# A change to a kernel

A Trainium2 kernel in raw Bass. Each change is traced through the code before it is run; then its result is given, and at the end why.

## The inputs

From the reference program:

~~~python
D_MODEL = 1024
BATCH = 1
SEQ = 1024
DEPTH = 1
N_MEM = 256
GDN_HEADS = 4
GDN_HEAD_DIM = 128
GDN_CONV = 4
GDN_CHUNK = 64
SWA_HEADS = 8
SWA_HEAD_DIM = 64
DILATED_BRANCHES = ((128, 1), (512, 4), (2048, 16))
SWA_BLOCK = 128
MEM_HEADS = 4
MEM_HEAD_DIM = D_MODEL // MEM_HEADS
D_FF = 2816
EPS = 1e-6
GDN_W = GDN_HEADS * GDN_HEAD_DIM
SWA_W = SWA_HEADS * SWA_HEAD_DIM
MIX_W = GDN_W + SWA_W
IN_SIZES = (GDN_W, GDN_W, GDN_W, GDN_W, GDN_HEADS, GDN_HEADS, SWA_W, SWA_W, SWA_W)
IN_COLS = sum(IN_SIZES)
IN_SPLITS = tuple(int(c) for c in np.cumsum(IN_SIZES)[:-1])
kernel_name = "hybrid_gdn_dilated_alibi_macaron_sandwich"
_drawn_inputs = setup_inputs
def setup_inputs(seed: int = 0) -> dict:
    key = jax.random.key(seed)
    ks = iter(jax.random.split(key, 40))
    nrm = lambda shape, fan_in: jax.random.normal(next(ks), shape, jnp.float32) * (fan_in ** -0.5)
    gain = lambda n: 1.0 + 0.05 * jax.random.normal(next(ks), (DEPTH, n), jnp.float32)
    x = jax.random.normal(next(ks), (BATCH, SEQ, D_MODEL), jnp.float32)
    mem = jax.random.normal(next(ks), (BATCH, N_MEM, D_MODEL), jnp.float32)
    a_log = jnp.log(jax.random.uniform(next(ks), (DEPTH, GDN_HEADS), jnp.float32, 1.0, 16.0))
    dt = jnp.exp(jax.random.uniform(next(ks), (DEPTH, GDN_HEADS), jnp.float32,
                                    np.log(1e-3), np.log(1e-1)))
    dt_bias = dt + jnp.log(-jnp.expm1(-dt))
    return {
        "x": x,
        "mem": mem,
        "ffn1_pre_g": gain(D_MODEL),
        "ffn1_w_gate": nrm((DEPTH, D_MODEL, D_FF), D_MODEL),
        "ffn1_w_up": nrm((DEPTH, D_MODEL, D_FF), D_MODEL),
        "ffn1_w_down": nrm((DEPTH, D_FF, D_MODEL), D_FF),
        "ffn1_post_g": gain(D_MODEL),
        "mix_pre_g": gain(D_MODEL),
        "w_in": nrm((DEPTH, D_MODEL, IN_COLS), D_MODEL),
        "gdn_conv_w": nrm((DEPTH, GDN_CONV, 3 * GDN_W), GDN_CONV),
        "gdn_a_log": a_log,
        "gdn_dt_bias": dt_bias,
        "gdn_norm_g": gain(GDN_HEAD_DIM),
        "w_out": nrm((DEPTH, MIX_W, D_MODEL), MIX_W),
        "mix_post_g": gain(D_MODEL),
        "mem_pre_g": gain(D_MODEL),
        "mem_kv_g": gain(D_MODEL),
        "mem_wq": nrm((DEPTH, D_MODEL, D_MODEL), D_MODEL),
        "mem_wk": nrm((DEPTH, D_MODEL, D_MODEL), D_MODEL),
        "mem_wv": nrm((DEPTH, D_MODEL, D_MODEL), D_MODEL),
        "mem_wo": nrm((DEPTH, D_MODEL, D_MODEL), D_MODEL),
        "mem_post_g": gain(D_MODEL),
        "ffn2_pre_g": gain(D_MODEL),
        "ffn2_w_gate": nrm((DEPTH, D_MODEL, D_FF), D_MODEL),
        "ffn2_w_up": nrm((DEPTH, D_MODEL, D_FF), D_MODEL),
        "ffn2_w_down": nrm((DEPTH, D_FF, D_MODEL), D_FF),
        "ffn2_post_g": gain(D_MODEL),
    }
def setup_inputs(seed=0):
    import zlib
    import numpy as np
    out = dict(_drawn_inputs(seed))
    spreads = {}
    factors = {'ffn2_pre_g': 2.937, 'ffn2_post_g': 4.208}
    for name, (base, spread) in spreads.items():
        noise = np.random.default_rng([zlib.crc32(name.encode()), seed]).standard_normal(out[name].shape)
        drawn = base * np.exp(spread * noise) if base else spread * noise
        out[name] = __import__('jax').numpy.asarray(drawn.astype(out[name].dtype))
    for name, factor in factors.items():
        out[name] = (out[name] * factor).astype(out[name].dtype)
    return out
~~~

## The kernel

This version passes the check below. Parts that the changes do not touch are left out, as marked.

~~~python
from contextlib import ExitStack
import math
import concourse.bass as bass
from concourse import mybir
F32 = mybir.dt.float32
F32R = mybir.dt.float32r
I32 = mybir.dt.int32
ACT = mybir.ActivationFunctionType
ALU = mybir.AluOpType
AXX = mybir.AxisListType.X
P = 128
D = 1024
S = 1024
NMEM = 256
KT = D // P
TOK = 512
HALVES = S // TOK
# ... lines 18 to 23 stand in the diff
GW = GH * GD
AB0 = 4 * GW
# ... lines 26 to 34 left out
def up_parts(nb):
    return [("c", 2 * nb, 1, "ad")]
def dn_parts(c):
    return [("r", CH[c] // 2, TT, "adad" if c == 0 else "dddd")] * 2
N_FF = F0[-1] + CH[-1]
PAIRS = N_FF // 2
WIDE_PARTS = [("w", PAIRS, TT, "adad")]
# ... lines 42 to 47 left out
def ffn_stages(f, h, c0, c1):
    for c in range(c0, c1):
# ... lines 50 to 56 stand in the diff
STAGES += list(ffn_stages(1, 0, 0, 2))
STAGES += [("out1", ROW_PARTS), ("up102a", up_parts(4)), ("q1", [("c", KT, 1, "ad")]), ("up102b", up_parts(2)),
           ("dn102", dn_parts(2)), ("o1", ROW_PARTS), ("up103", up_parts(CH[3])), ("dn103", dn_parts(3))]
STAGES += list(ffn_stages(1, 1, 0, 4))
START = {}
DONE = []
# ... lines 63 to 70 left out
        START[name] = len(DONE)
        for kind, n, tiles, engines in parts:
# ... lines 73 to 115 left out
PRE_GAIN = (4, 0, 0, 1, 1, 2, 3, 2, 3)
POST_GAIN = ("ffn1_post_g", "ffn1_post_g", "mix_post_g", "mem_post_g", "mix_post_g", "mem_post_g",
# ... lines 118 to 129 stand in the diff
N_CONST = 7 + 3 * (1 + len(LEVELS))
N_SMALL = 10
UNITS = AH * TT
# ... lines 133 to 148 stand in the diff
    t = [("idle", 0, 0), ("ab", 0, 0), ("ab", 1, 0), ("idle", 0, 0), ("idle", 0, 0), ("ab", 2, 0)]
    for l in range(TT):
        if h and l == 2:
            t += [("idle", 0, 0)] * 2
# ... lines 153 to 171 left out
def hybrid_layer(nc, t):
    ctx = ExitStack()
    with ctx:
        cursor = [16512]
        def at(name, shape, off, dt=F32):
            return nc.alloc_sbuf_tensor_at(name, shape, dt, offset=off)
# ... lines 178 to 186 left out
        K = 1024
        sm = small("sm", [P, 28, 16])
        assert cursor[0] <= 18432
        XB = 18432
# ... lines 191 to 193 left out
        HA = WL + 12 * K
        HC = HA + 32 * K
        OT = HC + 32 * K
        CZ = OT + 16 * K
# ... lines 198 to 205 left out
        km_ring = at("km_ring", [P, 2, 2, NMEM], XB + 12 * K)
        k_asis = at("k_asis", [P, 2, 2, TOK], XB, F32R)
        q_asis = at("q_asis", [P, 2, 2, TOK], XB + 8 * K, F32R)
        w_raw = at("w_raw", [P, RING, D], WR)
        w_hi = at("w_hi", [P, RING, D], WH, F32R)
# ... lines 211 to 216 stand in the diff
        sg = at("sg", [P, 2, TOK], HC + 24 * K)
        prod = at("prod", [P, 2, TOK], HC + 28 * K)
        res_hc = at("res_hc", [P, TT, D], HC)
        x_half1 = at("x_half1", [P, TT, D], HC)
        act_out = at("act_out", [P, 2, 2, TOK], HC + 16 * K, F32R)
        act_in = at("act_in", [P, 4, 2, 2, TOK], HC, F32R)
        combo = [(at("s1_hi", [P, TT, TOK], HC, F32R), at("s1_lo", [P, TT, TOK], HC + 8 * K, F32R)),
# ... lines 224 to 231 stand in the diff
        part = at("part", [P, 4, TOK], HC + 24 * K)
        oT = at("oT", [P, TT, D], OT)
        res_cz = at("res_cz", [P, TT, D], CZ)
        memx = at("memx", [P, TT, D], CZ)
        km_made = at("km_made", [P, KT, NMEM], OT)
# ... lines 237 to 243 left out
        stage_of = (at("stage0", [P, 8, TOK], OT), at("stage1", [P, 8, TOK], AR))
        qm = (at("qm0", [P, KT, TOK], OT), at("qm1", [P, KT, TOK], CZ))
        km_all = at("km1", [P, KT, NMEM], CZ + 16 * K)
        lc = at("lc", [P, 4, BW], CZ)
# ... lines 248 to 253 stand in the diff
        junk_c = at("junk_c", [P, D], HC + 4 * K)
        ident = small("ident", [P, P])
# ... lines 256 to 259 left out
        g_pre = small("g_pre", [P, 5, KT])
# ... lines 261 to 282 left out
        km_dram = scratch("km_dram", (P, KT, NMEM))
        vm_dram = scratch("vm_dram", (2, P, 2, D), F32R)
        bias_dram = scratch("bias_dram", (AH, P, BW))
        stat_dram = scratch("stat_dram", (AH // 2, 2, TOK, 4))
        RES = (oT, oT, res_hc, oT, res_cz, res_cz, oT, res_cz)
# ... lines 288 to 297 stand in the diff
        def norm_steps(r, q):
            nt = PRE_TILES[q] if q is not None else TT
            steps = [REST] * LEAD.get(q, 0)
# ... lines 301 to 309 left out
        act_stored = [sem("act_stored0"), sem("act_stored1")]
        act_landed = [sem("act_landed0"), sem("act_landed1")]
        whole_ok = sem("whole_ok")
        summed_ok = sem("summed_ok")
        combo_hi = sem("combo_hi")
        combo_lo = sem("combo_lo")
        st_landed = sem("st_landed")
        st_sums = sem("st_sums")
        st_hi = sem("st_hi")
# ... lines 319 to 329 left out
        w_lo_ok = sem("w_lo_ok")
        pe_done = sem("pe_done")
        acc_act = sem("acc_act")
        acc_dve = sem("acc_dve")
        act_hi_ok = sem("act_hi_ok")
        act_lo_ok = sem("act_lo_ok")
# ... lines 336 to 342 left out
        pre_lo = sem("pre_lo")
# ... lines 344 to 352 left out
        kv_made = sem("kv_made")
# ... lines 354 to 438 left out
        def st_source(q):
            t, i = q // 7, q % 7
            return (st_block(t, 0, 0), st_t[:, 0, :], st_t[:, 1, :], st_block(t, 0, 1),
                    st_block(t, 1, 0), st_block(t, 1, 1), st_block(t, 0, 1))[i]
        def st_moving(i, k):
# ... lines 444 to 447 left out
            hi, lo = combo[{1: 0, 2: 1, 4: 2, 5: 3}[i]]
# ... lines 449 to 452 left out
        def by_act(tile, what):
            return 5 * tile + ("p1", "p5", "u2", "gate0", "gate1").index(what) + 1
# ... lines 455 to 461 stand in the diff
        def qk_slot(h, n, part):
            return (stage_r, arena_r)[h][:, STAGING[h][2 * (n % 2) + part], :]
# ... lines 464 to 473 left out
        def _(sp):
            g = [0]
            def load(view, src):
                i = g[0]
                g[0] += 1
                if i >= RING:
                    sp.wait_ge(w_lo_ok, i - RING + 1)
                sp.dma_start(view(w_raw, i), src).then_inc(w_landed[i % RING], 16)
            def up(f, c, j0, j1):
                gate, upw = (t["ffn1_w_gate"], t["ffn1_w_up"]) if f == 0 else (t["ffn2_w_gate"], t["ffn2_w_up"])
                for j in range(j0, j1):
                    load(cview, wcols(gate, (F0[c] + j) * P))
                    load(cview, wcols(upw, (F0[c] + j) * P))
# ... lines 487 to 492 left out
            def act_store(h, tile, slot):
                sp.dma_start(act_dram[h][tile].bitcast(F32), act_out[:, slot].bitcast(F32)).then_inc(act_stored[slot], 16)
            def up_store(h, j, b):
                sp.wait_ge(act_lo_ok, b + 1)
                act_store(h, j, b % 2)
            def st_load(tile):
                slot = tile % 2
                if tile:
                    sp.wait_ge(st_landed, 32 * tile)
                for up_, w in enumerate((t["ffn1_w_gate"], t["ffn1_w_up"])):
                    sp.dma_start(st_raw[:, slot, up_, :].rearrange("p (k n) -> p k n", k=KT),
                                 wcols(w, (SJ0 + tile) * P)).then_inc(st_landed, 16)
            def st_store(tile):
                for h in range(HALVES):
                    sp.wait_ge(act_lo_ok, act_of(tile, h))
                    act_store(h, SJ0 + tile, h)
            n_act = [0]
            def act_load(h, j, user):
                m = n_act[0]
                n_act[0] += 1
                if user is not None:
                    sp.wait_ge(pe_done, DONE[user])
                if m >= 2:
                    sp.wait_ge(act_landed[m % 2], 32 * (m // 2))
                for k in range(2):
                    sp.dma_start(act_in[:, m % 4, k].bitcast(F32), act_dram[h][2 * j + k].bitcast(F32)).then_inc(act_landed[m % 2], 16)
# ... lines 519 to 532 left out
            for k in range(2):
                sp.dma_start(memx[:, k, :], t["mem"][0][k * P:(k + 1) * P, :]).then_inc(mem_in[k], 16)
            load(cview, wcols(t["mem_wk"], 0))
            load(cview, wcols(t["mem_wk"], P))
# ... lines 537 to 553 stand in the diff
                st_store(tile - 2)
# ... lines 555 to 557 left out
            sp.wait_ge(st_lo, 7 * (NST - 1))
            wide_rows(0, 0)
            st_store(NST - 2)
            sp.wait_ge(st_lo, NQ)
            wide_rows(0, 1)
            sp.wait_ge(st_pe, NQ - 5)
            act_load(0, 0, None)
            act_load(0, 1, None)
            wide_rows(1, 0)
# ... lines 567 to 596 stand in the diff
                if m:
# ... lines 598 to 622 left out
        def _(pool):
# ... lines 624 to 628 left out
            def finish():
                if job[0] is not None:
                    for _ in job[0]:
                        pass
                job[0] = None
# ... lines 634 to 865 left out
            def chain(*jobs):
                for j in jobs:
                    yield from j
# ... lines 869 to 873 left out
            pool.dma_start(g_pre[:, 0, :], t["ffn1_pre_g"][0].rearrange("(k p) -> p k", p=P)).then_inc(gain_in[1], 16)
# ... lines 875 to 883 left out
            na, nd = EVC[BANK[START["vm"]] - 1]
            pool.wait_ge(acc_act, na)
            pool.wait_ge(acc_dve, nd)
            pool.dma_start(km_dram, km_made[:]).then_inc(kv_made, 16)
            for _ in norm(None, 2):
# ... lines 889 to 906 stand in the diff
                pass
# ... lines 908 to 929 left out
            pool.wait_ge(pe_done, DONE[START["gdn1"] - 1])
# ... lines 931 to 1003 left out
        def _(pe):
# ... lines 1005 to 1010 left out
            def finish():
                if job[0] is not None:
                    for _ in job[0]:
                        pass
                job[0] = None
            def chain(*jobs):
                for j in jobs:
                    yield from j
# ... lines 1019 to 1041 left out
            def cgran(op, sub, n=TOK, m=P):
                i = g[0]
                g[0] += 1
                xh, xl = op
                hi, lo = cview(w_hi, i), cview(w_lo, i)
                pe.wait_ge(w_lo_ok, i + 1)
                bank_free(BANK[i])
                out = A[BANK[i] % NBANK][0:m, 0:n]
                q, fresh[0] = fresh[0], None
                for k in range(KT):
                    if q is not None:
                        pe.wait_ge(pre_lo, q * KT + k + 1)
                    pe.matmul(out, hi[:, k, 0:m], xh[:, k, 0:n], start=(k == 0), stop=False)
                    pe.matmul(out, hi[:, k, 0:m], xl[:, k, 0:n], start=False, stop=False)
                    done = pe.matmul(out, lo[:, k, 0:m], xh[:, k, 0:n], start=False, stop=(k == KT - 1))
                    if k == KT - 1:
                        done.then_inc(pe_done, 1)
                    if k in KCUT[sub]:
                        tick()
            def rgroup(op, n, tiles, subs, act0=None, mix0=None):
                xh, xl = op
                for j in range(n):
# ... lines 1064 to 1066 left out
                    hi, lo = rview(w_hi, i), rview(w_lo, i)
# ... lines 1068 to 1072 left out
                    for tt in range(tiles):
# ... lines 1074 to 1077 left out
                        for k in range(2):
                            kk = 2 * j + k
# ... lines 1080 to 1082 left out
                        if j == n - 1 or tt == tiles - 1:
                            done.then_inc(pe_done, 1)
# ... lines 1085 to 1088 left out
            def up(op, nb, sub):
                for _ in range(2 * nb):
                    cgran(op, sub)
                blk[0] += nb
            def strassen():
                for n in range(3):
                    bank_free(BANK[LAST_UP] + 1 + n)
                for q in range(NQ):
                    tile, i = q // 7, q % 7
                    pe.wait_ge(st_lo, q + 1)
                    if q == 1:
                        pe.wait_ge(combo_lo, 4 * TT)
# ... lines 1101 to 1108 left out
                    elif i == 4:
                        pe.wait_ge(st_copied, by_act(tile, "u2"))
# ... lines 1111 to 1117 stand in the diff
                        xh, xl = st_moving(i, k)
                        pe.matmul(out, hi[:, ws], xh, start=(opens and k == 0), stop=False, skip_group_check=not opens)
                        pe.matmul(out, hi[:, ws], xl, start=False, stop=False, skip_group_check=not opens)
                        done = pe.matmul(out, lo[:, ws], xh, start=False, stop=(k == TT - 1), skip_group_check=not opens)
                    done.then_inc(st_pe, 1)
                blk[0] += 2 * NST
            def wide(sub):
                first = g[0]
                for j in range(PAIRS):
                    for ch in range(2):
                        i = g[0]
                        g[0] += 1
                        hi, lo = rview(w_hi, i), rview(w_lo, i)
                        pe.wait_ge(w_lo_ok, i + 1)
                        if ch == 0:
                            pe.wait_ge(act_landed[j % 2], 32 * (j // 2 + 1))
                        if j == 0 and ch == 0:
                            pe.wait_ge(st_added, by_dve(NST - 1, "up0"))
                            pe.wait_ge(st_copied, by_act(NST - 1, "gate1"))
                        for tt in range(TT):
                            out = (SB[tt] if ch else A[(BANK[i] + tt) % NBANK])[:]
                            ts = slice(tt * P, (tt + 1) * P)
                            for k in range(2):
                                kk = 2 * j + k
# ... lines 1142 to 1145 left out
                            if j == PAIRS - 1 or tt == TT - 1:
                                done.then_inc(pe_done, 1)
# ... lines 1148 to 1150 left out
            def long_rows(subs, n0):
                for j in range(PAIRS):
# ... lines 1153 to 1155 left out
                    hi, lo = rview(w_hi, i), rview(w_lo, i)
                    pe.wait_ge(w_lo_ok, i + 1)
                    pe.wait_ge(act_landed[m % 2], 32 * (m // 2 + 1))
                    for tt in range(TT):
# ... lines 1160 to 1163 left out
                        for k in range(2):
                            kk = 2 * j + k
# ... lines 1166 to 1169 left out
                        if j == PAIRS - 1 or tt == TT - 1:
                            done.then_inc(pe_done, 1)
# ... lines 1172 to 1192 left out
            def idle(n):
                for _ in range(n):
                    yield
            def norm_stats(r, q):
                yield from idle(norm_ticks(r, q))
            def norm(r, q):
                yield from norm_stats(r, q)
                if q is not None:
                    yield from norm_turn(q)
            def norm_turn(q):
                nt = PRE_TILES[q]
# ... lines 1204 to 1209 stand in the diff
                        pe.wait_ge(pre_lo, q * KT + k - 3)
                    for tt in range(nt):
                        tr = pe.transpose(PRE_BANKS[q][k % len(PRE_BANKS[q])][:, tt * P:(tt + 1) * P],
                                          XN[q][:, tt, k * P:(k + 1) * P], ident[:])
                    tr.then_inc(pre_tr, 1)
                    if k % 2:
                        yield
# ... lines 1217 to 1478 left out
            def ffn(f, op, c0, c1, sub, sub_dn=2):
                for c in range(c0, c1):
                    up(op, CH[c], sub)
                    dn(c, sub_dn)
            pe.wait_ge(mask_st, N_IDENT)
# ... lines 1484 to 1498 stand in the diff
            job[0] = bias_job()
# ... lines 1500 to 1506 stand in the diff
            pe.wait_ge(mask_st, N_CONST)
            job[0] = mixer(0)
            z_in(ha, 3)
            qk_in(ha, 3)
            kv_in(ha, 3)
# ... lines 1512 to 1570 left out
            for tt in range(TT):
# ... lines 1572 to 1574 left out
                for kk in range(4):
                    hi, lo = rview(w_hi, i + kk // 2)[:, kk % 2, :], rview(w_lo, i + kk // 2)[:, kk % 2, :]
# ... lines 1577 to 1583 left out
        def _(act):
# ... lines 1585 to 1592 left out
            def finish():
                if job[0] is not None:
                    for _ in job[0]:
                        pass
                job[0] = None
            def chain(*jobs):
                for j in jobs:
                    yield from j
# ... lines 1601 to 1634 left out
            def copy_out(n, val, dst, cols=TOK):
                if EV[n][0] == "a":
                    act.wait_ge(pe_done, val)
                    act.activation(dst, A[n % NBANK][:, 0:cols], ACT.Copy).then_inc(acc_act, 1)
# ... lines 1639 to 1647 left out
            def rgroup(n, tiles, subs, dst_of, before=None, high=None):
                for j in range(n):
# ... lines 1650 to 1655 left out
                    def some(s, i=i, cut=cut):
                        for tt in cut[s]:
                            if before and EV[BANK[i] + tt][0] == "a":
                                before(tt)
                            if high:
                                act.wait_ge(pe_done, TILE0[i] + tt + 1)
                                act.activation(dst_of(tt), A[(BANK[i] + tt) % NBANK][:], ACT.Copy).then_inc(high, 1)
# ... lines 1663 to 1669 left out
            def st_split(q):
# ... lines 1671 to 1674 left out
                    act.wait_ge(st_sums, 4 * tile + TURN_OF_T[i])
# ... lines 1676 to 1686 stand in the diff
                if tile:
                    act.wait_ge(st_added, by_dve(tile - 1, "prod1"))
                act.activation(part[:, G1, :], st_bank(tile, 0)[:], ACT.Silu).then_inc(st_copied, 1)
# ... lines 1690 to 1696 stand in the diff
                    if i == 0 and tile:
                        st_last_gate(tile - 1)
                        st_act_hi_of(tile - 1, 0)
                    elif i == 1:
# ... lines 1701 to 1703 left out
                        act.activation(part[:, P1C, :], st_bank(tile, 0)[:], ACT.Copy).then_inc(st_copied, 1)
                        if tile:
                            st_act_hi_of(tile - 1, 1)
                    elif i == 2:
                        act.wait_ge(st_pe, 7 * tile + 2)
                        if tile:
                            act.wait_ge(act_lo_ok, act_of(tile - 1, 1))
                        act.activation(part[:, P5C, :], st_bank(tile, 1)[:], ACT.Copy).then_inc(st_copied, 1)
                    elif i == 3:
                        act.wait_ge(st_pe, 7 * tile + 3)
                        act.activation(part[:, U2C, :], st_bank(tile, 0)[:], ACT.Copy).then_inc(st_copied, 1)
# ... lines 1715 to 1725 left out
                st_last_gate(NST - 1)
                st_act_hi_of(NST - 1, 0)
                st_act_hi_of(NST - 1, 1)
# ... lines 1729 to 1741 stand in the diff
                    for ch in range(2):
                        i = section(sub)
                        if j == PAIRS - 1:
                            def out(i=i, ch=ch):
                                for tt in (0, 2):
                                    act.wait_ge(pe_done, TILE0[i] + tt + 1)
                                    bank = SB[tt] if ch else A[(BANK[i] + tt) % NBANK]
                                    act.activation(oT[:, tt, ch * TOK:(ch + 1) * TOK], bank[:], ACT.Copy).then_inc(acc_act, 1)
# ... lines 1750 to 1754 left out
            def up_out(h, j0, j1, sub):
                for j in range(j0, j1):
# ... lines 1757 to 1759 left out
                    def gate(i=i, b=b):
                        act.wait_ge(pe_done, DONE[i])
# ... lines 1762 to 1767 left out
                    def hi(i=i, b=b):
                        act.wait_ge(acc_dve, EV[BANK[i]][1])
                        uses = b // 2
                        if uses:
                            act.wait_ge(act_stored[b % 2], 16 * uses)
                        act.activation(act_out[:, b % 2, 0, :], prod[:, b % 2, :], ACT.Copy).then_inc(act_hi_ok, 1)
                    pend[1] = hi
            def up(j0, j1, sub):
                for j in range(j0, j1):
                    b = blk[0]
                    blk[0] += 1
                    i = section(sub)
                    def gate(i=i, b=b):
                        act.wait_ge(pe_done, DONE[i])
                        if b >= 2:
                            act.wait_ge(acc_dve, EV[up_turn[b - 2]][1])
                        act.activation(sg[:, b % 2, :], A[BANK[i] % NBANK][:], ACT.Silu).then_inc(acc_act, 1)
                    pend[0] = gate
                    i = section(sub)
                    up_turn.append(BANK[i])
                    def hi(i=i, b=b, j=j):
                        act.wait_ge(acc_dve, EV[BANK[i]][1])
                        act.activation(act_hi[:, j, :], prod[:, b % 2, :], ACT.Copy).then_inc(act_hi_ok, 1)
                    pend[1] = hi
# ... lines 1792 to 1825 left out
            def qk_blocks(h, n0, n1, sub):
                for n in range(n0, n1):
                    i = section(sub)
                    def hi(i=i, n=n):
# ... lines 1830 to 1838 left out
            def norm_stats(r, q):
# ... lines 1840 to 1873 left out
            def norm(r, q):
                yield from norm_stats(r, q)
                if q is not None:
                    yield from norm_turn(q)
            def idle(n):
                for _ in range(n):
                    yield
            def norm_turn(q):
# ... lines 1882 to 1887 stand in the diff
                        yield
# ... lines 1889 to 1891 left out
            def mixer(h):
                def chunk(l, k):
# ... lines 1894 to 1907 left out
                    elif k == 3:
                        act.wait_ge(delta["U_psum"], n + 1)
                        act.activation(arena[:, U_, :], SB[0][:], ACT.Copy).then_inc(delta["U_sbuf"], 1)
# ... lines 1911 to 1918 left out
                    elif k == LEVEL0 + 12:
                        act.wait_ge(delta["vnew_psum"], n + 1)
                        act.activation(arena[:, VNEW, :], SB[1][:], ACT.Copy).then_inc(delta["vnew_sbuf"], 1)
# ... lines 1922 to 1949 left out
                for what, l, k in MIXER[h]:
# ... lines 1951 to 1986 left out
                    elif what == "conv":
# ... lines 1988 to 1991 left out
                        else:
# ... lines 1993 to 1995 left out
                            act.activation(hb[0][:, 4:8, :], qbT, ACT.Copy).then_inc(delta["mix_hi"], 1)
                    yield
            def memory(h):
# ... lines 1999 to 2007 left out
                for u in range(18):
                    n = h * 16 + u
                    if u < 16:
# ... lines 2011 to 2015 left out
                        act.activation(mpt[:, (u // TT) % 2, :, (u % TT) * P:(u % TT + 1) * P],
                                       B[2][:, 0:NMEM].rearrange("p (c q) -> p c q", c=2),
                                       ACT.Copy).then_inc(memo["pT_hi"], 1)
                    hd, d = u // TT - 1, u % TT
                    if hd >= 0 and d < 2:
# ... lines 2021 to 2023 left out
                        act.activation(dst[:, 2 * hd + d, :], B[3][:], ACT.Copy).then_inc(memo["out_hi"], 1)
                    yield
            act.dma_start(g_pre[:, 4, :], t["mem_kv_g"][0].rearrange("(k p) -> p k", p=P)).then_inc(gain_in[0], 16)
# ... lines 2027 to 2031 left out
            act.wait_ge(gain_in[0], 16)
# ... lines 2033 to 2046 stand in the diff
            act.activation(neg_a[:], neg_a[:], ACT.Exp).then_inc(neg_rdy, 1)
            job[0] = bias_job()
            wide(2)
# ... lines 2050 to 2056 stand in the diff
            z_in(3)
            qk_in(0, 3)
# ... lines 2059 to 2126 left out
        def _(dve):
# ... lines 2128 to 2140 left out
            def finish():
                if job[0] is not None:
                    for _ in job[0]:
                        pass
                job[0] = None
            def chain(*jobs):
                for j in jobs:
                    yield from j
            def split(j, now=False):
# ... lines 2150 to 2152 left out
                if j in (START["gdn0"] + 12, START["gdn1"] + 12):
                    dve.tensor_tensor(cview(w_hi, j)[:, :, 8:16], cview(w_raw, j)[:, :, 0:8],
                                      cview(w_hi, j)[:, :, 0:8].bitcast(F32), ALU.subtract).then_inc(w_lo_ok, 1)
                else:
                    dve.tensor_tensor(w_lo[:, j % RING, :], w_raw[:, j % RING, :], w_hi[:, j % RING, :].bitcast(F32),
                                      ALU.subtract).then_inc(w_lo_ok, 1)
# ... lines 2159 to 2165 left out
            def section(sub, between=None):
# ... lines 2167 to 2171 left out
                    first()
# ... lines 2173 to 2179 stand in the diff
                if second:
                    second()
# ... lines 2182 to 2186 left out
            def copy_out(n, val, dst, cols=TOK):
                if EV[n][0] == "d":
                    dve.wait_ge(pe_done, val)
# ... lines 2190 to 2199 left out
            def rgroup(n, tiles, subs, put):
                for j in range(n):
                    sub = subs[j] if isinstance(subs, tuple) else subs
                    if j < n - 1:
                        section(sub)
                        continue
                    cut = CUTS[tiles, sub]
                    i = g[0]
                    def some(s, i=i, cut=cut):
                        for tt in cut[s]:
                            put(tt, BANK[i] + tt, TILE0[i] + tt + 1)
                    section(sub, some)
                    pend[0] = lambda s=sub - 1, some=some: some(s)
            def rows_to(res, n, sub, tiles=TT):
                for ch in range(2):
# ... lines 2215 to 2221 stand in the diff
                b11, b12, b21, b22 = (st_block(tile, up_, k1) for k1 in range(2) for up_ in range(2))
                first, second, out = {1: (b12, b11, st_t[:, 0, :]), 2: (b22, st_t[:, 0, :], st_t[:, 1, :]),
# ... lines 2224 to 2239 left out
            def st_act_lo_of(tile, h):
                dve.wait_ge(act_hi_ok, act_of(tile, h))
                dve.tensor_tensor(act_out[:, h, 1, :], part[:, (U2C, P5C)[h], :], act_out[:, h, 0, :].bitcast(F32),
                                  ALU.subtract).then_inc(act_lo_ok, 1)
            def st_add(tile, which, bank, done, copied):
                dve.wait_ge(st_pe, 7 * tile + done)
                dve.wait_ge(st_copied, by_act(tile, copied))
                dve.tensor_tensor(part[:, which, :], st_bank(tile, bank)[:], part[:, which, :], ALU.add).then_inc(st_added, 1)
            def strassen():
# ... lines 2249 to 2278 left out
                st_act_lo_of(NST - 1, 0)
                st_prod_of(NST - 1, 1)
# ... lines 2281 to 2296 stand in the diff
                    dve.tensor_tensor(s3, a11, a21, ALU.subtract).then_inc(summed_ok, 1)
                    dve.wait_ge(summed_ok, 4 * k + 2)
# ... lines 2299 to 2307 stand in the diff
                for j in range(PAIRS):
                    for ch in range(2):
                        i = section(sub)
                        if j == PAIRS - 1:
                            def out(i=i, ch=ch):
                                for tt in (1, 3):
                                    dve.wait_ge(pe_done, TILE0[i] + tt + 1)
# ... lines 2315 to 2324 left out
            def up_out(j0, j1, sub):
                for j in range(j0, j1):
                    b = blk[0]
                    blk[0] += 1
                    gi = section(sub)
                    i = section(sub)
                    def mul(i=i, gi=gi, b=b):
                        dve.wait_ge(acc_act, EV[BANK[gi]][1])
                        dve.wait_ge(pe_done, DONE[i])
                        if b >= 2:
                            dve.wait_ge(act_hi_ok, b - 1)
                        dve.tensor_tensor(prod[:, b % 2, :], A[BANK[i] % NBANK][:], sg[:, b % 2, :], ALU.mult).then_inc(acc_dve, 1)
                    def lo(b=b):
                        dve.wait_ge(act_hi_ok, b + 1)
                        dve.tensor_tensor(act_out[:, b % 2, 1, :], prod[:, b % 2, :], act_out[:, b % 2, 0, :].bitcast(F32),
                                          ALU.subtract).then_inc(act_lo_ok, 1)
                    pend[0] = mul
                    pend[1] = lo
            def up(j0, j1, sub):
                for j in range(j0, j1):
                    b = blk[0]
                    blk[0] += 1
                    gi = section(sub)
                    i = section(sub)
                    def mul(i=i, gi=gi, b=b):
                        dve.wait_ge(acc_act, EV[BANK[gi]][1])
                        dve.wait_ge(pe_done, DONE[i])
                        if b >= 2:
                            dve.wait_ge(act_hi_ok, b - 1)
                        dve.tensor_tensor(prod[:, b % 2, :], A[BANK[i] % NBANK][:], sg[:, b % 2, :], ALU.mult).then_inc(acc_dve, 1)
                    def lo(j=j, b=b):
                        dve.wait_ge(act_hi_ok, b + 1)
                        dve.tensor_tensor(act_lo[:, j, :], prod[:, b % 2, :], act_hi[:, j, :].bitcast(F32),
                                          ALU.subtract).then_inc(act_lo_ok, 1)
                    pend[0] = mul
                    pend[1] = lo
# ... lines 2361 to 2406 left out
            def qk_blocks(h, n0, n1, sub):
                for n in range(n0, n1):
                    i = section(sub)
                    def lo(i=i, n=n):
# ... lines 2411 to 2424 left out
            def norm_stats(r, q):
# ... lines 2426 to 2449 left out
            def norm(r, q):
                yield from norm_stats(r, q)
                if q is not None:
                    yield from norm_turn(q)
            def idle(n):
                for _ in range(n):
                    yield
            def norm_turn(q):
                w = PRE_TILES[q] * P
                for k in range(KT):
                    dve.wait_ge(pre_hi, q * KT + k + 1)
                    dve.scalar_tensor_tensor(out=OPER[q][1][:, k, 0:w], in0=PRE_BANKS[q][k % len(PRE_BANKS[q])][:, 0:w],
                                             scalar=g_pre[:, PRE_GAIN[q], k:k + 1],
                                             in1=OPER[q][0][:, k, 0:w].bitcast(F32),
                                             op0=ALU.mult, op1=ALU.subtract).then_inc(pre_lo, 1)
                    if k % 2:
                        yield
# ... lines 2467 to 2744 left out
            for _ in first:
# ... lines 2746 to 2752 stand in the diff
                n_vm[0] += 1
                cs = slice(ch * TOK, (ch + 1) * TOK)
                dve.wait_ge(vm_hi_ok, n_vm[0])
                dve.tensor_tensor(vm_made[1][:, tt, cs], A[turn % NBANK][:], vm_made[0][:, tt, cs].bitcast(F32),
# ... lines 2757 to 2766 stand in the diff
            dve.wait_ge(mask_st, N_CONST)
            job[0] = bias_job()
            wide(2)
# ... lines 2770 to 2776 stand in the diff
            z_in(3)
# ... lines 2778 to 2879 left out
~~~

## The check

Each version is built for the chip and then run in the instruction-level simulator with its race detector on. The run must end, and the outputs must be finite and agree with the reference within bounds. A version can fail by a data race, a semaphore race, a deadlock, NaN or inf, wrong values, a read of memory that it has not written, or a refusal by the build. The simulator fills memory that was never written with NaN and refuses most reads of bytes that still belong to an earlier tile. The race detector takes semaphore waits and drains, with what follows from them, as order. Queue order serves between TensorE's matmuls and transposes, except in the row-tile case below; on another engine it does not order a compute instruction's write after an earlier compute instruction's read, whatever the distance. It also counts as data races, when nothing orders them, two engines on one PSUM bank and 32-partition quadrant, reads included; two matmuls from different row tiles of one tiling mode into one bank and quadrant; and two Pool instructions in which different Q7 cores both read or both write the same 16 partitions, the cores being counted from each operand's start partition. A wait on an engine's compute instruction covers its earlier compute instructions. Most reads of SBUF or PSUM bytes last written under another tensor's name are refused, padding included.

## Change 1, to the kernel above

~~~diff
--- before.py
+++ after.py
@@ -18,6 +18,7 @@
 TT = TOK // P
 CH = (6, 6, 6, 4)
 F0 = (0, 6, 12, 18)
+C0 = 4
 EPS = 1e-6
 GH, GD = 4, 128
 AH, AD = 8, 64
@@ -50,7 +51,7 @@
         yield f"up{f}{h}{c}", up_parts(CH[c])
         yield f"dn{f}{h}{c}", dn_parts(c)
 STAGES = [("km", [("c", KT, 1, "ad")]), ("vm", [("r", 4, 2, "d")] * 2)]
-STAGES += [("up000", up_parts(CH[0])), ("dn00", WIDE_PARTS), ("up010", up_parts(CH[0]))]
+STAGES += [("up000", up_parts(C0)), ("dn00", WIDE_PARTS), ("up010", up_parts(C0))]
 STAGES += [("gdn0", GDN_PARTS), ("z0", Z_PARTS), ("qk0", QK_PARTS), ("kv0", KV_PARTS), ("dn01", LONG_PARTS)]
 STAGES += [("out0", ROW_PARTS), ("gdn1", GDN_PARTS), ("q0", [("c", KT, 1, "ad")]), ("qk1", QK_PARTS), ("z1", Z_PARTS),
            ("o0", ROW_PARTS), ("kv1", KV_PARTS)]
@@ -118,12 +119,12 @@
              "ffn2_post_g", "ffn2_post_g")
 POST_C = (0.5, 0.5, 1.0, 1.0, 1.0, 1.0, 0.5, 0.5)
 POST_FROM = ("dn00", "dn01", "out0", "o0", "out1", "o1", "dn103", "dn113")
-SJ0 = CH[0]
-UP1 = CH[0] + HALVES * (N_FF - CH[0])
+SJ0 = C0
+UP1 = C0 + HALVES * (N_FF - CH[0])
 NST = N_FF - SJ0
 NQ = 7 * NST
 TURN_OF_T = {1: 1, 2: 2, 4: 3, 6: 4}
-LAST_UP = START["up000"] + 2 * CH[0] - 1
+LAST_UP = START["up000"] + 2 * C0 - 1
 HELD = (LAST_UP + 1, LAST_UP + 2)
 DN01_SUB = ((3,) * 6 + (4,) * 5, (4,) * PAIRS)
 N_IDENT = 4
@@ -133,16 +134,16 @@
 LB = 2 * P
 BW = TOK + LB
 BIAS_TICKS = 8
-COMBINE_LEAD = 4
-COMBINE_TICKS = 6
+TURN_LEAD = 3
+COMBINE_TICKS = 5
 KV_STORES = 5
 MEMO_TICKS = 19
 CHUNK_TICKS = 18
 LEVEL0 = 4
 Q0_SUB = (3,) * 8
-SLACK = {2: 2, 3: 4, 4: 1, 5: 8, 6: 1, 7: 4, 8: 4}
+SLACK = {3: 4, 4: 1, 5: 8, 6: 1, 7: 4, 8: 4}
 BETWEEN = {2: 1, 4: 1, 5: 2, 8: 2}
-LEAD = {2: 2}
+LEAD = {}
 REST = 99
 O0_SUB = (2, 2, 2, 3)
 def mixer_ticks(h):
@@ -211,6 +212,7 @@
         w_lo = at("w_lo", [P, RING, D], WL, F32R)
         ha = (at("ha_hi", [P, KT, TOK], HA, F32R), at("ha_lo", [P, KT, TOK], HA + 16 * K, F32R))
         hb = (at("hb_hi", [P, KT, TOK], AR, F32R), at("hb_lo", [P, KT, TOK], AR + 16 * K, F32R))
+        hm = (at("hm_hi", [P, KT, NMEM], HC + 16 * K, F32R), at("hm_lo", [P, KT, NMEM], HC + 24 * K, F32R))
         hc = (at("hc_hi", [P, KT, TOK], HC, F32R), at("hc_lo", [P, KT, TOK], HC + 16 * K, F32R))
         act_hi = at("act_hi", [P, 6, TOK], HC, F32R)
         act_lo = at("act_lo", [P, 6, TOK], HC + 12 * K, F32R)
@@ -224,8 +226,8 @@
                  (at("s2_hi", [P, TT, TOK], XB, F32R), at("s2_lo", [P, TT, TOK], XB + 8 * K, F32R)),
                  (at("s3_hi", [P, TT, TOK], CZ, F32R), at("s3_lo", [P, TT, TOK], CZ + 8 * K, F32R)),
                  (at("s4_hi", [P, TT, TOK], CZ + 16 * K, F32R), at("s4_lo", [P, TT, TOK], CZ + 24 * K, F32R))]
-        whole = at("whole", [P, 4, TOK], OT)
-        summed = at("summed", [P, 4, TOK], OT + 8 * K)
+        whole = (at("whole0", [P, KT, TOK], CZ + 16 * K), at("whole1", [P, KT, TOK], XB))
+        summed = at("summed", [P, 2, 4, TOK], OT)
         st_raw = at("st_raw", [P, 2, 2, D], WR)
         st_t = at("st_t", [P, 2, TOK], WR + 16 * K)
         st_w = at("st_w", [P, 4, 2, TOK], WR + 20 * K, F32R)
@@ -248,6 +250,7 @@
         fg_end = at("fg_end", [P, TT, D], AR)
         grow_z = at("grow_z", [P, D], CZ + 16 * K)
         junk_z = at("junk_z", [P, D], CZ + 20 * K)
+        junk_m = at("junk_m", [P, D], CZ)
         grow_a = at("grow_a", [P, D], AR + 20 * K)
         junk_a = at("junk_a", [P, D], AR + 24 * K)
         grow_c = at("grow_c", [P, D], HC)
@@ -288,10 +291,10 @@
         R_OF_Q = {3: 0, 4: 1, 5: 2, 6: 3, 7: 4, 8: 5}
         HALF_OF_R = (0, 1, 0, 0, 1, 1, 0, 1)
         XN = (memx, xbuf, x_half1, oT, oT, oT, oT, res_cz, res_cz)
-        OPER = (hb, ha, hb, ha, ha, hc, ha, hb, hb)
+        OPER = (hm, ha, hb, ha, ha, hc, ha, hb, hb)
         GROW = (grow_z, grow_z, grow_a, grow_c, grow_z, grow_z, grow_z, grow_z)
         JUNK_POST = (junk_z, junk_z, junk_a, junk_c, junk_z, junk_z, junk_z, junk_z)
-        JUNK_PRE = (junk_z, junk_z, junk_z, junk_z, junk_z, junk_a, junk_c, junk_z, junk_z)
+        JUNK_PRE = (junk_z, junk_m, junk_m, junk_z, junk_z, junk_a, junk_c, junk_z, junk_z)
         PRE_BANKS = [A[0:1] + SB + A[1:]] + [SB] * 8
         def x_turn(r, q):
             return r + 3 if r is not None else q
@@ -455,7 +458,7 @@
         def by_dve(tile, what):
             return 5 * tile + ("gate0", "up1", "up0", "prod0", "prod1").index(what) + 1
         def act_of(tile, h):
-            return CH[0] + 2 * tile + h + 1
+            return C0 + 2 * tile + h + 1
         def km_of(h, hd):
             return km_all[:, 2 * hd:2 * hd + 2, :] if h else km_ring[:, hd % 2, :, :]
         STAGING = ((4, 5, 6, 0), (1, 3, 7, 8))
@@ -537,17 +540,18 @@
             for j in range(2, KT):
                 load(cview, wcols(t["mem_wk"], j * P))
             rows(t["mem_wv"], 0, 4)
-            for j in range(CH[0]):
+            for j in range(C0):
                 up(0, 0, j, j + 1)
                 if j >= 3:
                     up_store(0, j - 3, j - 3)
+            sp.wait_ge(w_lo_ok, LAST_UP)
+            st_load(0)
+            for j in range(C0 - 3, C0 - 1):
+                up_store(0, j, j)
             sp.wait_ge(w_lo_ok, LAST_UP + 1)
-            st_load(0)
-            for j in range(3, 5):
-                up_store(0, j, j)
-            sp.wait_ge(pe_done, DONE[LAST_UP])
+            sp.wait_ge(pe_done, DONE[LAST_UP - 2])
             st_load(1)
-            up_store(0, 5, 5)
+            up_store(0, C0 - 1, C0 - 1)
             for tile in range(2, NST):
                 sp.wait_ge(st_lo, 7 * (tile - 1))
                 st_load(tile)
@@ -567,30 +571,30 @@
             st_store(NST - 1)
             wide_rows(1, 1)
             for slot in range(2):
-                sp.wait_ge(act_stored[slot], 16 * (CH[0] // 2 + NST))
+                sp.wait_ge(act_stored[slot], 16 * (C0 // 2 + NST))
             act_load(0, 2, None)
             for j in range(2, PAIRS):
                 wide_rows(j, 0)
                 if j + 1 < PAIRS:
                     act_load(0, j + 1, g0 + 2 * (j - 3) + 1 if j >= 3 else None)
                 wide_rows(j, 1)
-            for j in range(CH[0]):
+            for j in range(C0):
                 up(0, 0, j, j + 1)
                 if j >= 3:
                     up_store(1, j - 3, UP1 + j - 3)
             cols(t["w_in"], 0, 3)
-            up_store(1, 3, UP1 + 3)
+            up_store(1, C0 - 3, UP1 + C0 - 3)
             cols(t["w_in"], 3 * P, 2)
-            up_store(1, 4, UP1 + 4)
+            up_store(1, C0 - 2, UP1 + C0 - 2)
             cols(t["w_in"], 5 * P, 2)
-            up_store(1, 5, UP1 + 5)
+            up_store(1, C0 - 1, UP1 + C0 - 1)
             cols(t["w_in"], 7 * P, 5)
             load(lambda b, i: cview(b, i)[:, :, 0:8], wcols(t["w_in"], AB0, 8))
             z_in()
             qk_in()
             kv_in()
             for slot in range(2):
-                sp.wait_ge(act_stored[slot], 16 * (CH[0] + NST))
+                sp.wait_ge(act_stored[slot], 16 * (C0 + NST))
             g0 = g[0]
             for m in range(2 * PAIRS):
                 load(rview, wrows(t["ffn1_w_down"], 2 * (m % PAIRS) * P, m // PAIRS * TOK))
@@ -889,18 +893,11 @@
                 pass
             for ch in range(2):
                 cs = slice(ch * TOK, (ch + 1) * TOK)
+                pool.wait_ge(kv_made, 16)
                 pool.wait_ge(vm_hi_ok, 2 * ch + 2)
                 pool.wait_ge(acc_dve, EVC[BANK[START["vm"] + 4 * ch] + 1][1])
                 for part in range(2):
                     pool.dma_start(vm_dram[part][:, :, cs], vm_made[part][:, :, cs]).then_inc(kv_made, 16)
-            pool.wait_ge(pre_lo, 3 * KT)
-            pool.wait_ge(kv_made, 16 * KV_STORES)
-            for k in range(TT):
-                if k:
-                    pool.wait_ge(summed_ok, 4 * k)
-                for a, (op, kk) in enumerate(((ha, k), (ha, TT + k), (hb, k), (hb, TT + k))):
-                    pool.tensor_tensor(whole[:, a, :], op[0][:, kk, :].bitcast(F32), op[1][:, kk, :].bitcast(F32),
-                                       ALU.add).then_inc(whole_ok, 1)
             level_masks()
             small_loads()
             for _ in bias_job():
@@ -1111,7 +1108,7 @@
                     elif i == 6:
                         pe.wait_ge(st_added, by_dve(tile, "up1"))
                     out = st_bank(tile, (0, 1, 0, 2, 0, 1, 0)[i])[:]
-                    hi, lo = st_w[:, q % 4, 0, :], st_w[:, q % 4, 1, :]
+                    hi, lo = st_w[:, (q + 1) % 4, 0, :], st_w[:, (q + 1) % 4, 1, :]
                     opens = i in (0, 1, 3)
                     for k in range(TT):
                         ws = slice(k * P, (k + 1) * P)
@@ -1204,6 +1201,8 @@
                 for k in range(KT):
                     if k == 0:
                         pe.wait_ge(pre_xn, PRE_BASE[q] + nt)
+                        if q == 2:
+                            pe.wait_ge(pre_lo, 2 * KT)
                         if q == 6:
                             pe.wait_ge(delta["out_sbuf"], TT + 2)
                     elif k >= len(PRE_BANKS[q]):
@@ -1484,15 +1483,13 @@
             for _ in norm(None, 0):
                 pass
             ready(0)
-            job[0] = chain(norm(None, 1), idle(2), norm_stats(None, 2))
+            job[0] = chain(norm(None, 1), idle(2), norm_stats(None, 2), idle(TURN_LEAD), norm_turn(2))
             for _ in range(KT):
-                cgran(hb, 1, NMEM)
+                cgran(hm, 1, NMEM)
             for _ in range(2):
-                rgroup(hb, 4, 2, 2)
-            finish()
+                rgroup(hm, 4, 2, 2)
             ready(1)
-            job[0] = norm_turn(2)
-            up(ha, CH[0], 3)
+            up(ha, C0, 3)
             finish()
             pe.wait_ge(pre_lo, 3 * KT)
             strassen()
@@ -1500,7 +1497,7 @@
             wide(2)
             finish()
             job[0] = norm(0, 3)
-            up(hb, CH[0], 2)
+            up(hb, C0, 2)
             finish()
             ready(3)
             gdn_in(ha, 2)
@@ -1676,11 +1673,11 @@
                 if q >= 4:
                     act.wait_ge(st_pe, q - 3)
                 else:
-                    act.wait_ge(pe_done, DONE[LAST_UP if q == 1 else LAST_UP - 1])
-                act.activation(st_w[:, q % 4, 0, :], st_source(q), ACT.Copy).then_inc(st_hi, 1)
+                    act.wait_ge(pe_done, DONE[LAST_UP - 2 + min(q, 2)])
+                act.activation(st_w[:, (q + 1) % 4, 0, :], st_source(q), ACT.Copy).then_inc(st_hi, 1)
             def st_act_hi_of(tile, h):
                 act.wait_ge(st_added, by_dve(tile, ("prod0", "prod1")[h]))
-                act.wait_ge(act_stored[h], 16 * (CH[0] // 2 + tile))
+                act.wait_ge(act_stored[h], 16 * (C0 // 2 + tile))
                 act.activation(act_out[:, h, 0, :], part[:, (U2C, P5C)[h], :], ACT.Copy).then_inc(act_hi_ok, 1)
             def st_last_gate(tile):
                 act.wait_ge(st_pe, 7 * tile + 7)
@@ -1690,7 +1687,7 @@
             def strassen():
                 st_split(1)
                 flush()
-                act.wait_ge(act_lo_ok, CH[0])
+                act.wait_ge(act_lo_ok, C0)
                 st_split(2)
                 for q in range(NQ):
                     tile, i = q // 7, q % 7
@@ -1729,13 +1726,12 @@
                 blk[0] += 2 * NST
                 up_turn.extend([None] * (2 * NST))
             def combine_job():
-                yield from idle(COMBINE_LEAD)
                 for k in range(TT):
                     yield
                     yield
+                    act.wait_ge(summed_ok, 4 * k + 4)
                     for a in range(4):
-                        act.wait_ge(summed_ok, 4 * k + a + 1)
-                        act.activation(combo[a][0][:, k, :], summed[:, a, :], ACT.Copy).then_inc(combo_hi, 1)
+                        act.activation(combo[a][0][:, k, :], summed[:, k % 2, a, :], ACT.Copy).then_inc(combo_hi, 1)
                     yield from idle(COMBINE_TICKS - 2)
             def wide(sub):
                 for j in range(PAIRS):
@@ -1882,6 +1878,9 @@
                 w = PRE_TILES[q] * P
                 for k in range(KT):
                     act.wait_ge(pre_tr, q * KT + k + 1)
+                    if q in (1, 2):
+                        act.activation(whole[q - 1][:, k, :], PRE_BANKS[q][k % len(PRE_BANKS[q])][:], ACT.Copy,
+                                       scale=g_pre[:, PRE_GAIN[q], k:k + 1]).then_inc(whole_ok, 1)
                     act.activation(OPER[q][0][:, k, 0:w], PRE_BANKS[q][k % len(PRE_BANKS[q])][:, 0:w], ACT.Copy,
                                    scale=g_pre[:, PRE_GAIN[q], k:k + 1]).then_inc(pre_hi, 1)
                     if k % 2:
@@ -2033,14 +2032,12 @@
             for _ in first:
                 pass
             act.wait_ge(gain_in[1], 16)
-            job[0] = chain(norm(None, 1), idle(2), norm_stats(None, 2))
+            job[0] = chain(norm(None, 1), idle(2), norm_stats(None, 2), idle(TURN_LEAD), norm_turn(2), combine_job())
             cplain(KT, 1, lambda j: km_made[:, j, :], NMEM)
             for ch in range(2):
                 rgroup(4, 2, 2, lambda tt, ch=ch: vm_made[0][:, tt, ch * TOK:(ch + 1) * TOK], high=vm_hi_ok)
-            finish()
-            job[0] = chain(norm_turn(2), combine_job())
             flush()
-            up_out(0, 0, CH[0], 3)
+            up_out(0, 0, C0, 3)
             finish()
             strassen()
             act.wait_ge(const_in, 16 * N_SMALL)
@@ -2050,7 +2047,7 @@
             finish()
             flush()
             job[0] = norm(0, 3)
-            up_out(1, 0, CH[0], 2)
+            up_out(1, 0, C0, 2)
             finish()
             gdn_in(0, 2)
             job[0] = mixer(0)
@@ -2173,7 +2170,7 @@
                 split(i + 2)
                 if i == LAST_UP:
                     dve.wait_ge(st_landed, 32)
-                    dve.wait_ge(pe_done, DONE[LAST_UP - 2])
+                    dve.wait_ge(pe_done, DONE[LAST_UP - 1])
                     st_split(0)
                     st_sum(1)
                     st_sum(2)
@@ -2215,7 +2212,7 @@
                     rgroup(n, tiles, sub, lambda tt, turn, val, ch=ch: copy_out(turn, val, res[:, tt, ch * TOK:(ch + 1) * TOK]))
             def st_split(q):
                 dve.wait_ge(st_hi, q + 1)
-                dve.tensor_tensor(st_w[:, q % 4, 1, :], st_source(q), st_w[:, q % 4, 0, :].bitcast(F32),
+                dve.tensor_tensor(st_w[:, (q + 1) % 4, 1, :], st_source(q), st_w[:, (q + 1) % 4, 0, :].bitcast(F32),
                                   ALU.subtract).then_inc(st_lo, 1)
             def st_sum(q):
                 tile, i = q // 7, q % 7
@@ -2281,16 +2278,14 @@
                 st_act_lo_of(NST - 1, 1)
                 blk[0] += 2 * NST
             def combine_job():
-                yield from idle(COMBINE_LEAD)
                 for k in range(TT):
                     yield
-                    dve.wait_ge(whole_ok, 4 * k + 4)
-                    if k:
-                        dve.wait_ge(combo_lo, 4 * k)
-                    else:
-                        dve.wait_ge(kv_made, 16 * KV_STORES)
-                    a11, a12, a21, a22 = (whole[:, a, :] for a in range(4))
-                    s1, s2, s3, s4 = (summed[:, a, :] for a in range(4))
+                    dve.wait_ge(whole_ok, KT + TT + k + 1)
+                    dve.wait_ge(kv_made, 16 * (KV_STORES if k else 1))
+                    if k >= 2:
+                        dve.wait_ge(combo_lo, 4 * (k - 1))
+                    a11, a12, a21, a22 = (whole[h][:, kk, :] for h in range(HALVES) for kk in (k, TT + k))
+                    s1, s2, s3, s4 = (summed[:, k % 2, a, :] for a in range(4))
                     dve.tensor_tensor(s1, a21, a22, ALU.add).then_inc(summed_ok, 1)
                     dve.wait_ge(summed_ok, 4 * k + 1)
                     dve.tensor_tensor(s2, s1, a11, ALU.subtract).then_inc(summed_ok, 1)
@@ -2299,9 +2294,11 @@
                     dve.tensor_tensor(s4, a12, s2, ALU.subtract).then_inc(summed_ok, 1)
                     yield
                     yield
+                    if k == 0:
+                        dve.wait_ge(kv_made, 16 * KV_STORES)
                     for a in range(4):
                         dve.wait_ge(combo_hi, 4 * k + a + 1)
-                        dve.tensor_tensor(combo[a][1][:, k, :], summed[:, a, :], combo[a][0][:, k, :].bitcast(F32),
+                        dve.tensor_tensor(combo[a][1][:, k, :], summed[:, k % 2, a, :], combo[a][0][:, k, :].bitcast(F32),
                                           ALU.subtract).then_inc(combo_lo, 1)
                     yield from idle(COMBINE_TICKS - 3)
             def wide(sub):
@@ -2746,7 +2743,7 @@
                 pass
             split(1)
             dve.wait_ge(gain_in[1], 16)
-            job[0] = chain(norm(None, 1), idle(2), norm_stats(None, 2))
+            job[0] = chain(norm(None, 1), idle(2), norm_stats(None, 2), idle(TURN_LEAD), norm_turn(2), combine_job())
             cplain(KT, 1, lambda j: km_made[:, j, :], NMEM)
             n_vm = [0]
             def vm_put(tt, turn, val, ch):
@@ -2757,10 +2754,8 @@
                                   ALU.subtract).then_inc(acc_dve, 1)
             for ch in range(2):
                 rgroup(4, 2, 2, lambda tt, turn, val, ch=ch: vm_put(tt, turn, val, ch))
-            finish()
-            job[0] = chain(norm_turn(2), combine_job())
             flush()
-            up_out(0, CH[0], 3)
+            up_out(0, C0, 3)
             finish()
             strassen()
             dve.wait_ge(const_in, 16 * N_SMALL)
@@ -2770,7 +2765,7 @@
             finish()
             flush()
             job[0] = norm(0, 3)
-            up_out(0, CH[0], 2)
+            up_out(0, C0, 2)
             finish()
             gdn_in(0, 2)
             job[0] = mixer(0)
~~~

### Trace

1. Hunks in order.
- `C0 = 4` is added; `up000` and `up010` shrink from 6 to 4 blocks.
- `SJ0`, `UP1` and `LAST_UP` are rewritten.
- Tick constants change.
- `hm` is added at HC+16K. `whole` becomes two tensors (CZ+16K and XB), `summed` is doubled at OT, and `junk_m` is added at CZ. `OPER[0]` and `JUNK_PRE` follow.
- `act_of` uses C0.
- SP: `up_store`, `st_load` and `act_stored` counts change.
- Pool: a `kv_made` wait is added and the `whole` sums are removed.
- PE: `st_w` index `(q + 1) % 4`, a `pre_lo` wait at q=2, and a new job chain.
- ACT: `st_split` waits, `combine_job`, and `whole` copies in `norm_turn`.
- DVE: the `pe_done` wait at LAST_UP, the `st_w` index and `combine_job`.

2. Numbers. N_FF = 18+4 = 22, PAIRS = 11, NST = 22-4 = 18, NQ = 126. Stage `km` takes 8 granules and `vm` takes 8, so `up000` is granules 16..23 and LAST_UP = 23. `HA = WL + 12 * K`, with 4 KiB per ring slot, gives RING = 3.

3. Does `st_load(0)` overwrite a raw granule still in use? It fills WR..WR+8K, ring slots 0 and 1, which hold granules 21 and 22. `sp.wait_ge(w_lo_ok, LAST_UP)` means that 23 splits are done, 0..22. `st_load(1)` fills WR+8K..16K: raw slot 2 (granule 23) and, with the three rings adjacent as the aliases imply, w_hi slot 0 (granule 21). The waits are `w_lo_ok` 24 and `DONE[LAST_UP - 2]`, which is granule 21. Both close.

4. `st_t` lies on w_hi slot 1 (granule 22), and DVE waits `DONE[LAST_UP - 1]`. `st_w` entries 0..3 lie on w_hi slot 2 and w_lo slots 0, 1, 2. q=0 uses entry 1 (granule 21), q=1 entry 2 (22), q=2 entry 3 (23), q=3 entry 0 (23). `DONE[LAST_UP - 2 + min(q, 2)]` gives 21, 22, 23, 23. PE, ACT and DVE all use `(q + 1) % 4`. From q=4 on, reuse waits `st_pe` q-3, which is the previous user q-4. Closed.

5. The new `whole` buffers. whole1 at XB overlies `xbuf`, the q=1 input. ACT writes it at q=2 only after `pre_tr` reaches 17, so the q=1 transposes are done. s2_hi[k] and s2_lo[k] have the bytes of whole1[k] and whole1[TT+k]; s4 has the same relation to whole0. ACT writes them after `summed_ok` 4k+4, when all four sums of that k have read them. The `_lo` write waits `combo_hi`. s1 on HC overlies `x_half1`, but ACT starts `combine_job` after its own `norm_turn(2)` has waited for the last `pre_tr`, 24. Closed.

6. `summed` is 2*4*2K = 16K, exactly OT..CZ. Half 0 overlies `km_made` (8K). DVE waits `kv_made` 16 for k=0. Can a vm store supply those 16? Pool now waits `kv_made` 16 before it issues them, so only the km store can. For k=1 the wait is 16*5. k=2 reuses half 0 after `combo_lo` 4, which covers k=0. Closed. The place of `vm_made` is not printed.

7. `hm` covers HC+16K..32K, where `act_out`, `sg` and `prod` also lie. Their first writes follow `pe_done` of an up000 granule, issued after every vm matmul; the Trainium skill's TensorE page says matmuls complete in program order. Closed.

8. `act_stored`. up000 stores b=0..3, two per slot, and `C0 // 2` = 2. Strassen stores 18 per slot, so 16*20 is the total. With up010's 4 blocks it is 22 = C0+NST. `act_of(17, 1)` = 4+34+2 = 40. Consistent.

9. Block numbering in up010. PE, ACT and DVE run `blk[0] += 2 * NST` after strassen, so the first up010 block is b = 4+36 = 40. Its lo is the 41st `act_lo_ok` increment. SP uses `UP1 = C0 + HALVES * (N_FF - CH[0])` = 4 + 2*16 = 36. Before the change NST was 16 and `UP1` was 38 = 6+32, which matched. Is 36 compensated elsewhere? `up_store(h, j, b)` uses b only for `sp.wait_ge(act_lo_ok, b + 1)` and `b % 2`. The parity stays right (36 and 40 are even), but the waits are 37, 38, 39, 40 instead of 41, 42, 43, 44. The earlier `st_store(NST - 1)` already waited `act_of(17, 1)` = 40. All four new waits are therefore met before up010 produces anything.

10. Does another wait order the first store after its producer? Let G = START["up010"]. At j=3 SP has issued loads up to G+7; load G+7 waits `w_lo_ok` >= G+7-3+1 = G+5, which is the split of G+4. DVE makes that split in section G+2 by `split(i + 2)`. Block 0's `mul` and `lo` are put in `pend` after section G+1. In section G+2 the order is `first()`, then `split(i + 2)`, then `if second: second()`. So `lo` of block 40, the write of `act_out[:, 0, 1, :]`, comes on DVE after the increment that releases SP. SP then issues `act_store(1, 0, 0)`, which reads `act_out[:, 0]`, hi and lo. A few lines of `section` are left out, but the printed ones put `second()` after the split.

11. Could the write be held until the store ends? ACT's `hi` for b=40 waits `act_stored[0]` 16*20, which the strassen stores alone meet; this store is the 21st. DVE's `lo` waits only `act_hi_ok` 41. Neither direction is ordered: the DMA reads slot 0 while ACT and DVE write it. If it lands early it also stores the last strassen tile's bytes into `act_dram[1][0]`. No count is short, so the loose waits do not hang.

12. Other places. `whole_ok` totals 16; k=3 waits 8+4+3+1 = 16. SP's DRAM tiles SJ0+tile run 4..21. The PE `pre_lo` 2*KT wait at q=2 follows the q=1 turn in the same chain on each engine. How the ticks fall is partly left out; no cycle shows in the printed waits.

13. Weighing. The ring aliases, the combination step and the store counts close. `UP1` is four too small, so up010's stores to `act_dram[1]` have no effective wait on the activation they copy, and block 0 has no other order with DVE's `lo`. The race detector should meet this unordered DMA read against the ACT and DVE writes of `act_out` before any output is compared; wrong values would be the consequence behind it. The forecast is a data race on `act_out` slot 0.

Verdict before the run: it fails with a data race (chance of passing: 4 in 100).

### Result

The version failed with a data race.

~~~text
RaceCondition: Single-core race (core 0)
READ(act_out_78) without proper synchronization with prior op WRITE(act_out_78) which is Activation instruction #399, but this READ is only synchronized with Activation instructions through #398. The current op is SDMA packets on HWDGE queue of SP (qSPDynamicHW) engines 0,1,2,3,4,5,6,7,8,9,10,11,12,13,14,15 (#154 on engine 0).
Prior Instruction I-16996 : ACT Activation wait:S[act_stored0]>=320 out=[dt.float32r@act_out_78_set:[[2048, 128], [1, 512]]] in=[dt.float32@prod_75_set:[[1024, 128], [1, 512]], 0, 1, 0] func=ActivationFunctionType.Copy  update:S[act_hi_ok]++1
Current Instruction I-446 :  SP DMACopy wait:S[act_lo_ok]>=37 out=[dt.float32@act_dram_set+2883584:[[1024, 128], [1, 1024]]] in=[dt.float32@act_out_78_set:[[2048, 128], [1, 1024]]] queue=qSPDynamicHW mode=Copy oob_is_err=True cce_op=AluOpType.bypass single_packet=False ant_dge_precooked=True  update:S[act_stored0]+=16
~~~

## Trying a fix

Steps 9 to 11 found this. The SP copy's `act_lo_ok` >= 37 is `UP1` 36 plus 1; ACT's write of `act_out`, waiting `act_stored0` >= 320, is block 40. `UP1` kept `CH[0]` in its subtraction; it must be C0 + 2 * (N_FF - C0) = 40.

~~~diff
--- before.py
+++ after.py
@@ -121,5 +121,5 @@
 POST_FROM = ("dn00", "dn01", "out0", "o0", "out1", "o1", "dn103", "dn113")
 SJ0 = C0
-UP1 = C0 + HALVES * (N_FF - CH[0])
+UP1 = C0 + HALVES * (N_FF - C0)
 NST = N_FF - SJ0
 NQ = 7 * NST
~~~

The four stores now wait for 41 to 44, each its own block's `lo`; slots keep their parity. A stricter wait could deadlock, but at `j = 3` SP has already issued granules through the eighth of up010, beyond what DVE needs to reach the first `lo`, and later stores follow more loads. Totals of 22 stores per slot agree. The remaining risk is a later fault, in partly unprinted tick placement, which the first one hid. Chance of passing: 85 in 100.

The patched version passed the check.

The run confirms that the waits of 41 to 44 order the four stores after the writes they copy, and that no deadlock or later fault shows; the patched version was not run on a chip. The try's argument against a deadlock leaned on `section`, of which some lines are left out; the pass settles it for the simulator. The patch cures the fault, gives up nothing of the change, and adds only the order that each store needs. Another place to mend would be the base that `up_store` is given at its calls, but `UP1` feeds all four.

## Why change 1 failed

The deciding rule is that a wait for a count orders a DMA read after a write only if the count takes in an increment that comes after that write: its own, or one of an instruction ordered after it, as DVE's `lo` is after ACT's `hi` through `act_hi_ok`. The check's description and the message give it: the detector accepts semaphore waits and drains, with what follows from them, as order. Before the change `SJ0` and `UP1` both took the block count from `CH[0]`, so SP's constant followed the engines' `blk[0]`. On a chip the same missing order could store stale or half-written activations into `act_dram[1]`.

The trace in hindsight. The forecast was right, and step 9 decided it. The result settles step 10's question whether an earlier wait orders the store after its producer: for ACT's `hi` write it does not. Step 10 argued through DVE's `lo`, while the reported pair is ACT's write and the SP read, which step 13 also named. Step 10 rested partly on left-out lines of `section`, step 3 on adjacent ring aliases, and step 12 left the tick schedule open; the pass of the patched version shows no fault from the last two in the simulator. One detail of step 11 is false: the strassen stores alone give 16*18 = 288 on slot 0, and up000's two stores bring it to 320, as step 8 counts; the conclusion that this store is the 21st stands.

To carry over. When a change moves blocks from one phase to another, recompute every running block number that a different engine keeps as a constant, and compare its wait value with the increments already guaranteed before that point.
